# Semaphore ordering in the hand-synchronised mixer kernel: norm-2 squares, down-projection PSUM hand-off, and wait consumption on SP and PE

A Trainium2 kernel in raw Bass, reviewed for correctness before it was run.

## The reference

~~~python
import jax, jax.numpy as jnp
from jax import lax
import numpy as np
D_MODEL = 1024
BATCH = 1
SEQ = 1024
DEPTH = 1
BRANCH_WIDTH = D_MODEL // 2
HEAD_DIM = 64
N_BRANCH = 4
CONV_WIDTH_A = BRANCH_WIDTH
CONV_K = 3
NSA_HEADS = BRANCH_WIDTH // HEAD_DIM
NSA_KV_GROUPS = 2
NSA_REP = NSA_HEADS // NSA_KV_GROUPS
NSA_WIDTH = NSA_HEADS * HEAD_DIM
KV_WIDTH = NSA_KV_GROUPS * HEAD_DIM
CMP_BLOCK = 32
CMP_STRIDE = 16
SLC_BLOCK = 64
SLC_TOPN = 16
WIN = 512
Q_BLOCK = 128
NEG = -1e30
FORCE = 1e6
POOL_WINDOWS = (2, 4, 8, 16)
POOL_GROUPS = len(POOL_WINDOWS)
POOL_GROUP_DIM = BRANCH_WIDTH // POOL_GROUPS
POOL_WIDTH = BRANCH_WIDTH
SGU_CHUNK = 128
SGU_GROUPS = 4
SGU_WIDTH = BRANCH_WIDTH
SGU_GROUP_DIM = SGU_WIDTH // SGU_GROUPS
D_FF = 2816
FF_CONV_K = 3
RMS_EPS = 1e-6
IN_SPLITS = (CONV_WIDTH_A, CONV_WIDTH_A, CONV_WIDTH_A, NSA_WIDTH, 6 * KV_WIDTH, 3 * NSA_HEADS,
             POOL_WIDTH, 2 * SGU_WIDTH, N_BRANCH * D_MODEL)
N_IN = sum(IN_SPLITS)
kernel_name = 'hybrid_gated_parallel_mixer'
def rms_norm(x, g, eps=RMS_EPS):
    xf = x.astype(jnp.float32)
    y = xf * lax.rsqrt(jnp.mean(xf * xf, axis=-1, keepdims=True) + eps)
    return (y * g.astype(jnp.float32)).astype(x.dtype)
def causal_dwconv(x, w):
    k, s = w.shape[0], x.shape[1]
    xp = jnp.pad(x, ((0, 0), (k - 1, 0), (0, 0)))
    return sum(w[j] * xp[:, j:j + s] for j in range(k))
def split_columns(z):
    offs, acc = [], 0
    for n in IN_SPLITS[:-1]:
        acc += n
        offs.append(acc)
    return jnp.split(z, offs, axis=-1)
def overlap_matrix(n_cmp, n_slc):
    cs = np.arange(n_cmp) * CMP_STRIDE
    ce = cs + CMP_BLOCK
    ss = np.arange(n_slc) * SLC_BLOCK
    se = ss + SLC_BLOCK
    ov = np.minimum(ce[:, None], se[None]) - np.maximum(cs[:, None], ss[None])
    return np.clip(ov, 0, None).astype(np.float32) / CMP_BLOCK
def nsa_mixer(q, kv, gates, qk_g, cmp_pe, cmp_w1, cmp_w2):
    b, s, _ = q.shape
    g_, r_, dk = NSA_KV_GROUPS, NSA_REP, HEAD_DIM
    q = rms_norm(q.reshape(b, s, g_, r_, dk), qk_g[0])
    kv = kv.reshape(b, s, 6, g_, dk)
    k_c, v_c, k_s, v_s, k_w, v_w = [kv[:, :, i] for i in range(6)]
    n_cmp = (s - CMP_BLOCK) // CMP_STRIDE + 1
    cidx = np.arange(n_cmp)[:, None] * CMP_STRIDE + np.arange(CMP_BLOCK)[None]
    def compress(t, j):
        blk = t[:, cidx] + cmp_pe[j][None, None, :, None, :]
        flat = blk.transpose(0, 1, 3, 2, 4).reshape(b, n_cmp, g_, CMP_BLOCK * dk)
        return jax.nn.silu(flat @ cmp_w1[j]) @ cmp_w2[j]
    kc = rms_norm(compress(k_c, 0), qk_g[1])
    vc = compress(v_c, 1)
    c_end = jnp.asarray(cidx[:, -1])
    n_slc = s // SLC_BLOCK
    top_n = min(SLC_TOPN, n_slc)
    ks = rms_norm(k_s, qk_g[2]).reshape(b, n_slc, SLC_BLOCK, g_, dk).transpose(0, 3, 1, 2, 4)
    vs = v_s.reshape(b, n_slc, SLC_BLOCK, g_, dk).transpose(0, 3, 1, 2, 4)
    ov = jnp.asarray(overlap_matrix(n_cmp, n_slc))
    pad = ((0, 0), (WIN, 0), (0, 0), (0, 0))
    kw = jnp.pad(rms_norm(k_w, qk_g[3]), pad)
    vw = jnp.pad(v_w, pad)
    scale = HEAD_DIM ** -0.5
    bi = jnp.arange(b)[:, None, None, None]
    gi = jnp.arange(g_)[None, None, :, None]
    jblk = jnp.arange(n_slc)
    def block(i):
        start = i * Q_BLOCK
        qb = lax.dynamic_slice_in_dim(q, start, Q_BLOCK, axis=1)
        t = start + jnp.arange(Q_BLOCK)
        sc = jnp.einsum('bqgrd,bngd->bqgrn', qb, kc).astype(jnp.float32) * scale
        cval = c_end[None, :] <= t[:, None]
        pc = jax.nn.softmax(jnp.where(cval[None, :, None, None, :], sc, NEG), axis=-1)
        pc = pc * jnp.any(cval, axis=-1)[None, :, None, None, None]
        o_c = jnp.einsum('bqgrn,bngd->bqgrd', pc.astype(vc.dtype), vc)
        imp = jnp.einsum('bqgrn,nj->bqgj', pc, ov)
        jt = (t // SLC_BLOCK)[:, None]
        future = jblk[None, :] > jt
        forced = (jblk[None, :] == 0) | (jblk[None, :] == jt) | (jblk[None, :] == jt - 1)
        imp = jnp.where(forced[None, :, None, :], FORCE, jnp.where(future[None, :, None, :], NEG, imp))
        _, idx = lax.top_k(imp, top_n)
        ksel = ks[bi, gi, idx].reshape(b, Q_BLOCK, g_, top_n * SLC_BLOCK, dk)
        vsel = vs[bi, gi, idx].reshape(b, Q_BLOCK, g_, top_n * SLC_BLOCK, dk)
        kpos = (idx[..., None] * SLC_BLOCK + jnp.arange(SLC_BLOCK)).reshape(b, Q_BLOCK, g_, top_n * SLC_BLOCK)
        ss_ = jnp.einsum('bqgrd,bqgkd->bqgrk', qb, ksel).astype(jnp.float32) * scale
        smask = (kpos <= t[None, :, None, None])[:, :, :, None, :]
        ps = jax.nn.softmax(jnp.where(smask, ss_, NEG), axis=-1)
        o_s = jnp.einsum('bqgrk,bqgkd->bqgrd', ps.astype(vsel.dtype), vsel)
        kwb = lax.dynamic_slice_in_dim(kw, start, Q_BLOCK + WIN, axis=1)
        vwb = lax.dynamic_slice_in_dim(vw, start, Q_BLOCK + WIN, axis=1)
        kp = start - WIN + jnp.arange(Q_BLOCK + WIN)
        wmask = (kp[None, :] <= t[:, None]) & (kp[None, :] > t[:, None] - WIN) & (kp[None, :] >= 0)
        sw = jnp.einsum('bqgrd,bkgd->bqgrk', qb, kwb).astype(jnp.float32) * scale
        pw = jax.nn.softmax(jnp.where(wmask[None, :, None, None, :], sw, NEG), axis=-1)
        o_w = jnp.einsum('bqgrk,bkgd->bqgrd', pw.astype(vwb.dtype), vwb)
        return o_c, o_s, o_w
    o_c, o_s, o_w = lax.map(block, jnp.arange(s // Q_BLOCK))
    def unblock(o):
        return o.transpose(1, 0, 2, 3, 4, 5).reshape(b, s, NSA_HEADS, dk)
    gt = jax.nn.sigmoid(gates.reshape(b, s, NSA_HEADS, 3))
    o = gt[..., 0:1] * unblock(o_c) + gt[..., 1:2] * unblock(o_s) + gt[..., 2:3] * unblock(o_w)
    return o.reshape(b, s, NSA_WIDTH)
def pool_mixer(p, w_pool, scale):
    b, s, c = p.shape
    maxw = max(POOL_WINDOWS)
    cs = jnp.pad(jnp.cumsum(p.astype(jnp.float32), axis=1), ((0, 0), (maxw, 0), (0, 0)))
    cnt = jnp.arange(1, s + 1).astype(jnp.float32)
    groups = []
    for gi, w in enumerate(POOL_WINDOWS):
        c0, c1 = gi * POOL_GROUP_DIM, (gi + 1) * POOL_GROUP_DIM
        wsum = cs[:, maxw:, c0:c1] - cs[:, maxw - w:maxw - w + s, c0:c1]
        groups.append(wsum / jnp.minimum(cnt, float(w))[None, :, None])
    pooled = jnp.concatenate(groups, axis=-1).astype(p.dtype) - p
    y = jnp.einsum('bsgc,gcd->bsgd', pooled.reshape(b, s, POOL_GROUPS, POOL_GROUP_DIM), w_pool)
    return y.reshape(b, s, c) * scale
def spatial_gating(z, norm_g, w_s, b_s):
    b, s, _ = z.shape
    z = jax.nn.gelu(z, approximate=False)
    u, v = jnp.split(z, 2, axis=-1)
    v = rms_norm(v, norm_g).reshape(b, s // SGU_CHUNK, SGU_CHUNK, SGU_GROUPS, SGU_GROUP_DIM)
    w = w_s * jnp.tril(jnp.ones((SGU_CHUNK, SGU_CHUNK), w_s.dtype))
    mixed = jnp.einsum('gts,bnsgc->bntgc', w, v) + b_s.T[None, None, :, :, None]
    return u * mixed.reshape(b, s, SGU_WIDTH)
def setup_inputs(seed: int = 0) -> dict:
    key = jax.random.key(seed)
    k = jax.random.split(key, 20)
    f32 = jnp.float32
    nrm = lambda kk, shape: jax.random.normal(kk, shape, f32)
    L = DEPTH
    return {
        'x': nrm(k[0], (BATCH, SEQ, D_MODEL)),
        'norm1_g': 1.0 + 0.1 * nrm(k[1], (L, D_MODEL)),
        'w_in': nrm(k[2], (L, D_MODEL, N_IN)) * D_MODEL ** -0.5,
        'conv_a_w': nrm(k[3], (L, CONV_K, CONV_WIDTH_A)) * CONV_K ** -0.5,
        'qk_norm_g': 1.0 + 0.1 * nrm(k[4], (L, 4, HEAD_DIM)),
        'cmp_pe': 0.5 * nrm(k[5], (L, 2, CMP_BLOCK, HEAD_DIM)),
        'cmp_w1': nrm(k[6], (L, 2, CMP_BLOCK * HEAD_DIM, HEAD_DIM)) * (CMP_BLOCK * HEAD_DIM) ** -0.5,
        'cmp_w2': nrm(k[7], (L, 2, HEAD_DIM, HEAD_DIM)) * HEAD_DIM ** -0.5,
        'pool_w': nrm(k[8], (L, POOL_GROUPS, POOL_GROUP_DIM, POOL_GROUP_DIM)) * POOL_GROUP_DIM ** -0.5,
        'pool_scale': 1.0 + 0.1 * nrm(k[9], (L, POOL_WIDTH)),
        'sgu_norm_g': 1.0 + 0.1 * nrm(k[10], (L, SGU_WIDTH)),
        'sgu_w': nrm(k[11], (L, SGU_GROUPS, SGU_CHUNK, SGU_CHUNK)) * SGU_CHUNK ** -0.5,
        'sgu_b': 1.0 + 0.1 * nrm(k[12], (L, SGU_GROUPS, SGU_CHUNK)),
        'w_branch': nrm(k[13], (L, N_BRANCH, BRANCH_WIDTH, D_MODEL)) * BRANCH_WIDTH ** -0.5,
        'w_o': nrm(k[14], (L, D_MODEL, D_MODEL)) * D_MODEL ** -0.5,
        'norm2_g': 1.0 + 0.1 * nrm(k[15], (L, D_MODEL)),
        'w_up': nrm(k[16], (L, D_MODEL, 2 * D_FF)) * D_MODEL ** -0.5,
        'conv_ff_w': nrm(k[17], (L, FF_CONV_K, D_FF)) * FF_CONV_K ** -0.5,
        'w_down': nrm(k[18], (L, D_FF, D_MODEL)) * D_FF ** -0.5,
    }
def reference(x, norm1_g, w_in, conv_a_w, qk_norm_g, cmp_pe, cmp_w1, cmp_w2, pool_w, pool_scale,
              sgu_norm_g, sgu_w, sgu_b, w_branch, w_o, norm2_g, w_up, conv_ff_w, w_down):
    b, s, d = x.shape
    for l in range(DEPTH):
        h = rms_norm(x, norm1_g[l])
        a_b, a_c, a_x, q, kv, nsa_g, pool_in, sgu_in, merge_g = split_columns(h @ w_in[l])
        out_a = a_b * causal_dwconv(a_c * a_x, conv_a_w[l])
        out_b = nsa_mixer(q, kv, nsa_g, qk_norm_g[l], cmp_pe[l], cmp_w1[l], cmp_w2[l])
        out_c = pool_mixer(pool_in, pool_w[l], pool_scale[l])
        out_d = spatial_gating(sgu_in, sgu_norm_g[l], sgu_w[l], sgu_b[l])
        gm = jax.nn.sigmoid(merge_g.reshape(b, s, N_BRANCH, d))
        merged = (gm[:, :, 0] * (out_a @ w_branch[l, 0]) + gm[:, :, 1] * (out_b @ w_branch[l, 1])
                  + gm[:, :, 2] * (out_c @ w_branch[l, 2]) + gm[:, :, 3] * (out_d @ w_branch[l, 3]))
        x = x + merged @ w_o[l]
        h2 = rms_norm(x, norm2_g[l])
        gate, up = jnp.split(h2 @ w_up[l], 2, axis=-1)
        x = x + (jax.nn.silu(causal_dwconv(gate, conv_ff_w[l])) * up) @ w_down[l]
    return x
_drawn_inputs = setup_inputs
def setup_inputs(seed=0):
    import zlib
    import numpy as np
    out = dict(_drawn_inputs(seed))
    spreads = {}
    factors = {'qk_norm_g': 8.0, 'sgu_norm_g': 2.76}
    for name, (base, spread) in spreads.items():
        noise = np.random.default_rng([zlib.crc32(name.encode()), seed]).standard_normal(out[name].shape)
        drawn = base * np.exp(spread * noise) if base else spread * noise
        out[name] = __import__('jax').numpy.asarray(drawn.astype(out[name].dtype))
    for name, factor in factors.items():
        out[name] = (out[name] * factor).astype(out[name].dtype)
    return out
~~~

## The kernel before

This version failed with a data race:

~~~text
RaceCondition: Single-core race (core 0)
WRITE(xv2_114) without proper synchronization with prior op WRITE(xv2_114) which is Activation instruction #788, but this WRITE is only synchronized with Activation instructions through #787.
Prior Instruction I-2431 : ACT Activation wait:S[x2_done]>=1 out=[dt.float32@xv2_114_set+1024:[[2048, 128], [1, 1024]], dt.float32@ssq_132_set:[[8, 128], [1, 1]]] in=[dt.float32@x2_81_set:[[8192, 128], [1, 1024]], 0, 1, 0] func=ActivationFunctionType.Square  update:S[sq_done]++1
Current Instruction I-2433 : ACT Activation wait:S[x2_done]>=2 out=[dt.float32@xv2_114_set+1024:[[2048, 128], [1, 1024]], dt.float32@ssq_132_set+1:[[8, 128], [1, 1]]] in=[dt.float32@x2_81_set+1024:[[8192, 128], [1, 1024]], 0, 1, 0] func=ActivationFunctionType.Square  update:S[sq_done]++1
~~~

Parts that the change does not touch are left out, as marked.

~~~python
from contextlib import ExitStack
import numpy as np
import concourse.bass as bass
from concourse import mybir
ALU = mybir.AluOpType
ACT = mybir.ActivationFunctionType
F32 = mybir.dt.float32
F32R = mybir.dt.float32r
BF16 = mybir.dt.bfloat16
AX = mybir.AxisListType.X
P = 128
S = 1024
DM = 1024
BW = 512
HD = 64
GROUPS = 2
REP = 4
N_BRANCH = 4
CMP_STRIDE = 16
CMP_BLOCK = 32
WIN = 512
D_FF = 2816
EPS = 1e-6
NEG = -1e30
POOL_WINDOWS = (2, 4, 8, 16)
TT = S // P
KT = DM // P
BK = BW // P
FT = D_FF // P
HALF = 512
NCMP = (S - CMP_BLOCK) // CMP_STRIDE + 1
CW = NCMP + 1
L16 = CMP_BLOCK // 2
KV = GROUPS * HD
COL_CONV = 0
COL_Q = 3 * BW
COL_KV = COL_Q + BW
COL_GATE = COL_KV + 6 * KV
COL_POOL = COL_GATE + 3 * GROUPS * REP
COL_SGU = COL_POOL + BW
COL_MERGE = COL_SGU + 2 * BW
QW = REP * HD
GW = 3 * REP
PW = QW + 6 * HD + GW
SPLITS = 7
CHAIN_TURN = 8 * TT + 11 + 3 * TT + 1
C_G1, C_G2, C_CA = 0, KT, 2 * KT
C_CF = C_CA + 3 * BK
C_PS = C_CF + 3 * FT
CHAN = C_PS + BK
SBUF_BASE = 16512
KB = 1024
# ... lines 53 to 68 left out
STAGES = (("merge1", 16, 16), ("conv", 12, 12), ("merge0", 16, 16), ("pool", 4, 4), ("v", 4, 0), ("merge2", 16, 16),
          ("u", 4, 4), ("merge3", 16, 16), ("wo", 8, 0), ("ff", 2 * FT, 2 * FT))
PIECE = {name: sum(n for _, n, _ in STAGES[:i]) for i, (name, _, _) in enumerate(STAGES)}
CHUNK = {name: sum(n for _, _, n in STAGES[:i]) for i, (name, _, _) in enumerate(STAGES)}
# ... lines 73 to 99 left out
def build(nc, x, norm1_g, w_in, conv_a_w, qk_norm_g, cmp_pe, cmp_w1, cmp_w2, pool_w, pool_scale,
          sgu_norm_g, sgu_w, sgu_b, w_branch, w_o, norm2_g, w_up, conv_ff_w, w_down, out):
    tasks, steps, unit_of, UNITS = attention_steps()
    NT = len(tasks)
    SS = NT * REP
    with ExitStack() as ctx:
        def place(name, at_kb, shape, dt):
            return nc.alloc_sbuf_tensor_at(name, shape, dt, offset=SBUF_BASE + int(at_kb * KB))
        def sem(name):
            return ctx.enter_context(nc.semaphore(name))
# ... lines 110 to 182 left out
        def small(name, shape, dt=F32):
            n = int(np.prod(shape[1:])) * (2 if dt == BF16 else 4)
            t = place(name, cur[0], shape, dt)
            cur[0] += -(-n // 32) * 32 / KB
# ... lines 187 to 218 left out
        bank = ctx.enter_context(nc.psum_tensor("bank", [P, 8, HALF], F32))
# ... lines 220 to 226 left out
        consts_made = sem("consts_made")
        sq_done = sem("sq_done")
        xa_done = sem("xa_done")
        xr_done = sem("xr_done")
# ... lines 231 to 312 left out
        d_mm = sem("d_mm")
        d_done = sem("d_done")
        out_done = sem("out_done")
        passed = sem("passed")
        dve_chain = sem("dve_chain")
        w_in_k = w_in[0].rearrange("(k p) n -> p k n", p=P)
# ... lines 319 to 330 left out
        RAW_AT = {0: 16, 2: 48, 4: 80, 1: 16, 3: 48, 5: 80}
        block = ctx.enter_context(nc.Block())
        @block.sync
        def _(sp):
            sp.dma_start(x_in[:, 0, :], x[0, 0:P, :]).then_inc(x_loaded[0], 16)
            for at, src, n in ((C_G1, norm1_g[0], KT), (C_G2, norm2_g[0], KT), (C_CA, conv_a_w[0].rearrange("j c -> (j c)"), 3 * BK),
                               (C_CF, conv_ff_w[0].rearrange("j c -> (j c)"), 3 * FT), (C_PS, pool_scale[0], BK)):
                sp.dma_start(chan_rows[at:at + n, :], src.rearrange("(k p) -> k p", p=P)).then_inc(const_loaded, 16)
            for j in range(2):
                sp.dma_start(pe_rows[j * L16:(j + 1) * L16, :].rearrange("l (h d) -> l h d", h=2),
                             cmp_pe[0, j].rearrange("(h l) d -> l h d", h=2)).then_inc(const_loaded, 16)
            for t in range(1, TT):
                sp.dma_start(x_in[:, t, :], x[0, t * P:(t + 1) * P, :]).then_inc(x_loaded[t], 16)
            sp.dma_start(gains[:, :, :].rearrange("p a d -> p (a d)"),
                         qk_norm_g[0].rearrange("a d -> (a d)").partition_broadcast(P)).then_inc(const2_loaded, 16)
            sp.dma_start(w2[:, :, :], cmp_w2[0].rearrange("j d e -> d j e")).then_inc(const2_loaded, 16)
            with sp.Fori(0, GROUPS) as g:
                q0 = sp.snap(g * QW + COL_Q)
                kv0 = sp.snap(g * HD)
                ga0 = sp.snap(g * GW + COL_GATE)
                for c in range(6):
                    after(sp, wpl_done, g * SPLITS, c - 1)
                    if c < 2:
                        sp.dma_start(raw_piece(c), w_in_k[:, 4 * c:4 * c + 4, bass.ds(q0, QW)]).then_inc(raw_loaded[c % 2], 16)
                    else:
                        for k in range(2):
                            kt = 2 * (c - 2) + k
                            cols = w_in[0, kt * P:(kt + 1) * P, COL_KV:COL_KV + 6 * KV].rearrange("p (j n) -> p j n", n=KV)
                            sp.dma_start(raw[:, c % 2, k * 6 * HD:(k + 1) * 6 * HD].rearrange("p (j n) -> p j n", j=6),
                                         cols[:, :, bass.ds(kv0, HD)]).then_inc(raw_loaded[c % 2], 16)
                    if c == 0:
                        sp.dma_start(graw[:, :, :], w_in_k[:, :, bass.ds(ga0, GW)]).then_inc(graw_loaded, 16)
                sp.wait_ge(wpl_done, g * SPLITS + SPLITS)
            def load(m, slot, dst, src):
                sp.wait_ge(pl_done, m + 1)
                sp.dma_start(dst, src).then_inc(piece_loaded[slot], 16)
            def ring_piece(slot, k=KT):
                return raw[:, slot, 0:k * P].rearrange("p (k n) -> p k n", k=k)
            def load_merge(b, turn, m0):
                g0 = [sp_value((turn * 2 + a) * P + (COL_MERGE + b * DM)) for a in range(2)]
                y0 = [sp_value((turn * 2 + a) * P) for a in range(2)]
                wb = w_branch[0, b].rearrange("(k p) n -> p k n", p=P)
                for a in range(2):
                    load(turn * 4 + (m0 + 2 * a), 0, ring_piece(0), w_in_k[:, :, bass.ds(g0[a], P)])
                    load(turn * 4 + (m0 + 2 * a + 1), 1, ring_piece(1, BK), wb[:, :, bass.ds(y0[a], P)])
            def sp_value(v):
                return v if isinstance(v, int) else sp.snap(v)
            with sp.Fori(0, KT // 2) as t:
                load_merge(1, t, PIECE["merge1"])
            for c in range(3 * BK):
                col = (BW, 2 * BW, 0)[c % 3] + (c // 3) * P
                load(PIECE["conv"] + c, c % 2, ring_piece(c % 2), w_in_k[:, :, col:col + P])
            with sp.Fori(0, KT // 2) as t:
                load_merge(0, t, PIECE["merge0"])
            sp.dma_start(pool_w32[:, :, :], pool_w[0].rearrange("g c d -> c g d")).then_inc(poolw_loaded, 16)
            for c in range(BK):
                load(PIECE["pool"] + c, c % 2, ring_piece(c % 2), w_in_k[:, :, COL_POOL + c * P:COL_POOL + (c + 1) * P])
            for c in range(4):
                load(PIECE["v"] + c, c % 2, raw[:, c % 2, :].rearrange("p (k n) -> p k n", k=2),
                     w_in_k[:, 2 * c:2 * c + 2, COL_SGU + BW:COL_SGU + 2 * BW])
            with sp.Fori(0, KT // 2) as t:
                load_merge(2, t, PIECE["merge2"])
            for c in range(BK):
                load(PIECE["u"] + c, c % 2, ring_piece(c % 2), w_in_k[:, :, COL_SGU + c * P:COL_SGU + (c + 1) * P])
            with sp.Fori(0, KT // 2) as t:
                load_merge(3, t, PIECE["merge3"])
            for c in range(KT):
                load(PIECE["wo"] + c, c % 2, raw[:, c % 2, :], w_o[0, c * P:(c + 1) * P, :])
            for t in range(TT):
                sp.wait_ge(mgl_done, t + 1)
                sp.dma_start(x2[:, t, :], x[0, t * P:(t + 1) * P, :]).then_inc(x2_loaded, 16)
                sp.wait_ge(x2_loaded, 16 * (t + 1))
            with sp.Fori(0, FT // 2) as t:
                cols = [sp.snap((t * 2 + a) * P + up * D_FF) for a in range(2) for up in range(2)]
                rows = [sp.snap(t * (2 * P * DM) + a * P * DM) for a in range(2)]
                for c in range(4):
                    load(t * 4 + (PIECE["ff"] + c), c % 2, ring_piece(c % 2),
                         w_up[0].rearrange("(k p) n -> p k n", p=P)[:, :, bass.ds(cols[c], P)])
                for a in range(2):
                    sp.wait_ge(wdl_done, t * 2 + (a + 1))
                    sp.dma_start(wd_raw[:, a, :], w_down[0].rearrange("r n -> (r n)")[bass.ds(rows[a], P * DM)].rearrange("(p n) -> p n", p=P)).then_inc(wd_loaded[a], 16)
            for t in range(TT):
                sp.wait_ge(d_done, (FT // 2 - 1) * TT + t + 1)
                sp.dma_start(out[0, t * P:(t + 1) * P, :], x2[:, t, :]).then_inc(out_done, 16)
            sp.wait_ge(out_done, 16 * TT)
        @block.gpsimd
        def _(pool):
            nc.gpsimd.memset(ident[:, :], 0.0).then_inc(consts_made, 1)
            nc.gpsimd.memset(tri[:, :], 0.0).then_inc(consts_made, 1)
            nc.gpsimd.memset(wstart[:, :], 0.0).then_inc(consts_made, 1)
            nc.gpsimd.memset(cmask[:, :, :], 0.0).then_inc(consts_made, 1)
            nc.gpsimd.memset(any31[:, :], 1.0).then_inc(consts_made, 1)
            nc.gpsimd.memset(zc[:, :], 0.0).then_inc(consts_made, 1)
            pool.wait_ge(consts_made, 6)
            nc.gpsimd.affine_select(out=ident[:, :], in_=ident[:, :], compare_op=ALU.not_equal, fill=1.0,
                                    base=0, pattern=[[-1, P]], channel_multiplier=1).then_inc(consts_made, 1)
            nc.gpsimd.affine_select(out=tri[:, :], in_=tri[:, :], compare_op=ALU.is_ge, fill=NEG,
                                    base=0, pattern=[[-1, P]], channel_multiplier=1).then_inc(consts_made, 1)
            nc.gpsimd.affine_select(out=wstart[:, :], in_=wstart[:, :], compare_op=ALU.is_gt, fill=NEG,
                                    base=0, pattern=[[1, P]], channel_multiplier=-1).then_inc(consts_made, 1)
            nc.gpsimd.affine_select(out=cmask[:, :, :], in_=cmask[:, :, :], compare_op=ALU.is_ge, fill=NEG,
                                    base=1 - CMP_BLOCK, pattern=[[P, TT], [-CMP_STRIDE, CW]],
                                    channel_multiplier=1).then_inc(consts_made, 1)
            nc.gpsimd.affine_select(out=any31[:, :], in_=any31[:, :], compare_op=ALU.is_ge, fill=0.0,
                                    base=1 - CMP_BLOCK, pattern=[[0, 1]], channel_multiplier=1).then_inc(consts_made, 1)
            pool.wait_ge(consts_made, 11)
            nc.gpsimd.tensor_copy(identb[:, :], ident[:, :]).then_inc(consts_made, 1)
            with pool.Fori(0, GROUPS) as g:
                for n, (i, kind, k0, keys, blocks) in enumerate(tasks):
                    pool.wait_ge(wgt_done, g * NT + n + 1)
                    pool.sem_inc(passed, 1)
                    for r in range(REP):
                        p = {"slc": p_slc, "win": p_win, "cmp": p_cmp}[kind][:, r, 0:keys]
# ... lines 444 to 456 left out
        def _(act):
            for t in range(TT + 2):
                if t < TT:
                    act.wait_ge(x_loaded[t], 16)
                    nc.scalar.activation(junk[:, :], x_in[:, t, :], ACT.Square,
                                         accum_out=ssq[:, t:t + 1]).then_inc(sq_done, 1)
                    act.wait_ge(xa_done, t + 1)
                    nc.scalar.activation(xa[:, t % 2, 1:2], xa[:, t % 2, 0:1], ACT.Sqrt).then_inc(xr_done, 1)
# ... lines 465 to 474 left out
            with act.Fori(0, GROUPS) as g:
# ... lines 476 to 533 left out
                for n, r, units in steps:
                    if n < NT:
                        i, kind, k0, keys, blocks = tasks[n]
                        s = n * REP + r
                        act.wait_ge(nmx_done, g * SS + s + 1)
                        if r == 0 and n >= 3:
                            act.wait_ge(t_done, g * UNITS + unit_of[n - 3] + tasks[n - 3][4])
                        p = {"slc": p_slc, "win": p_win, "cmp": p_cmp}[kind][:, r, 0:keys]
# ... lines 542 to 555 left out
            def high(m, slot, dst, src):
                act.wait_ge(piece_loaded[slot], (m // 2) * 16 + 16 if isinstance(m, int) else m)
                nc.scalar.activation(dst, src, ACT.Copy).then_inc(ph_done, 1)
            def high_ring(turn, per, m, c, slot):
# ... lines 560 to 562 left out
            def merge(b, turn, m0, c0, t0, last=False):
                for a in range(2):
                    for p in (2 * a, 2 * a + 1):
                        if not (last and p == 3):
                            high_ring(turn, 4, m0 + p + 1, c0 + p + 1, (p + 1) % 2)
                        if p == 2 * a:
# ... lines 569 to 623 left out
                m, ck_ = PIECE["u"] + q, CHUNK["u"] + q
                high_ring(0, 4, m + 1, ck_ + 1, (q + 1) % 2)
                act.wait_ge(mm_done, 2 + ck_ + 1)
                nc.scalar.activation(sgu_u[:, q, :], flat[:, (ck_ % 4) * 1024:(ck_ % 4 + 1) * 1024], ACT.Gelu).then_inc(u_done, 1)
            act.wait_ge(swT_done, 1)
            nc.scalar.activation(sgu_wh[:, :, :], bank[:, 4, :].rearrange("p (g t) -> p g t", g=BK), ACT.Copy).then_inc(swh_done, 1)
            act.wait_ge(acc_done, 2 + 3 * KT)
            act.wait_ge(vn_done, TT)
            for t in range(TT + 1):
                if t < TT:
                    if t >= 2:
                        act.wait_ge(mix_mm, t - 1)
                    nc.scalar.activation(sgu_vh[:, t % 2, :], sgu_v[:, t, :], ACT.Copy).then_inc(vsh_done, 1)
                if t >= 1:
                    act.wait_ge(mix_done, t)
                    nc.scalar.activation(outb_h[:, :, (t - 1) * P:t * P], sgu_m[(t - 1) % 2][:, :, :], ACT.Copy).then_inc(obh_done, 1)
            act.wait_ge(mix_mm, TT)
            with act.Fori(0, KT // 2 - 1) as t:
                merge(3, t, PIECE["merge3"], CHUNK["merge3"], 3 * KT)
            merge(3, KT // 2 - 1, PIECE["merge3"], CHUNK["merge3"], 3 * KT, last=True)
            act.wait_ge(mm_done, 2 + CHUNK["ff"])
            for k in range(KT):
                act.wait_ge(acc_done, 2 + 3 * KT + k + 1)
                nc.scalar.activation(actT_h[:, k, :], merged[:, k, :], ACT.Copy).then_inc(mgh_done, 1)
                high(PIECE["wo"] + k, k % 2, wo_h[:, k, :], raw[:, k % 2, :])
            for tg in range(2):
                for t in range(4 * tg, 4 * tg + 4):
                    act.wait_ge(x2_done, t + 1)
                    nc.scalar.activation(xv2[:, 1, :, :].rearrange("p k n -> p (k n)"), x2[:, t, :], ACT.Square,
                                         accum_out=ssq[:, t:t + 1]).then_inc(sq_done, 1)
                act.wait_ge(xa_done, TT + tg + 1)
                nc.scalar.activation(x2a[:, 1, 4 * tg:4 * tg + 4], x2a[:, 0, 4 * tg:4 * tg + 4], ACT.Sqrt).then_inc(xr_done, 1)
            for t in range(TT):
                act.wait_ge(xv_done, TT + t + 1)
                nc.scalar.activation(actT_h[:, :, t * P:(t + 1) * P], xv2[:, t % 2, :, :], ACT.Copy).then_inc(xh_done, 1)
            high_ring(0, 4, PIECE["ff"], CHUNK["ff"], 0)
            def ff(turn, last=False):
                m0, c0 = PIECE["ff"], CHUNK["ff"]
                for a in range(2):
                    high_ring(turn, 4, m0 + 2 * a + 1, c0 + 2 * a + 1, 1)
                    act.wait_ge(mm_done, turn * 4 + (2 + c0 + 2 * a + 1))
                    nc.scalar.activation(ffg[:, a, 2:], flat[:, 0:1024], ACT.Copy).then_inc(gcopy_done, 1)
                    if a == 1:
                        for k in range(2):
                            act.wait_ge(wd_loaded[k], turn * 16 + 16)
                            if not (isinstance(turn, int) and turn == 0):
                                act.wait_ge(d_mm, turn * TT)
                            nc.scalar.activation(wd_h[:, k, :], wd_raw[:, k, :], ACT.Copy).then_inc(wdh_done, 1)
                    if not (last and a == 1):
                        high_ring(turn, 4, m0 + 2 * a + 2, c0 + 2 * a + 2, 0)
                    act.wait_ge(ffc_done, turn * 2 + (a + 1))
                    nc.scalar.activation(ffc[:, a, :], ffc[:, a, :], ACT.Silu).then_inc(silu_done, 1)
                    act.wait_ge(freed, turn * 4 + (4 + c0 + 2 * a + 2))
                    nc.scalar.activation(ffa_h[:, a, :], ffc[:, a, :], ACT.Copy).then_inc(ffh_done, 1)
            ff(0)
            with act.Fori(1, FT // 2 - 1) as t:
                ff(t)
            ff(FT // 2 - 1, last=True)
        @block.vector
        def _(dve):
            ch = Chain(dve, dve_chain)
            def inverse_root(a, root, y, t, n, root_done, count):
                dve.wait_ge(root_done, count)
                ch.link(nc.vector.reciprocal(y, root))
                ch.link(nc.vector.tensor_tensor(t, y, y, ALU.mult))
                ch.link(nc.vector.tensor_tensor(t, t, a, ALU.mult))
                ch.link(nc.vector.tensor_scalar(t, t, -0.5, 1.5, ALU.mult, ALU.add))
                ch.link(nc.vector.tensor_tensor(y, y, t, ALU.mult))
            dve.sem_inc(freed, 4)
            dve.sem_inc(pl_done, 2)
            dve.sem_inc(wdl_done, 2)
            dve.sem_inc(acc_done, 2)
            dve.wait_ge(chan_turned, 1)
            ch.link(nc.vector.tensor_copy(chan[:, :], bank[:, 6, 0:CHAN]))
            nc.vector.tensor_copy(peT[:, :, :], bank[:, 6, CHAN:CHAN + 2 * L16].rearrange("p (j l) -> p j l", j=2)).then_inc(chan_done, 1)
            for t in range(TT + 2):
                if t < TT:
                    dve.wait_ge(sq_done, t + 1)
                    xs = xa[:, t % 2, :]
                    nc.vector.tensor_scalar(xs[:, 0:1], ssq[:, t:t + 1], 1.0 / DM, EPS, ALU.mult, ALU.add).then_inc(xa_done, 1)
                    inverse_root(xs[:, 0:1], xs[:, 1:2], xs[:, 2:3], xs[:, 3:4], 1, xr_done, t + 1)
                    if t >= 2:
                        dve.wait_ge(xT_done, t - 1)
                    nc.vector.tensor_scalar(xn[:, t % 2, :], x_in[:, t, :], xs[:, 2:3], None, ALU.mult).then_inc(xn_done, 1)
                if 1 <= t <= TT:
                    dve.wait_ge(xT_done, t)
                    b = (t - 1) % 2
                    if t >= 3:
                        dve.wait_ge(xl_done, t - 2)
                    src = bank[:, 2 * b:2 * b + 2, :].rearrange("p b (k n) -> p (b k) n", n=P)
                    nc.vector.tensor_tensor(xv[:, b, :, :], src, chan[:, C_G1:C_G1 + KT].unsqueeze(2).broadcast_to([P, KT, P]),
                                            ALU.mult).then_inc(xv_done, 1)
                if t >= 2:
                    b = (t - 2) % 2
                    dve.wait_ge(xh_done, t - 1)
                    cols = slice((t - 2) * P, (t - 1) * P)
                    nc.vector.tensor_tensor(actT_l[:, :, cols], xv[:, b, :, :], actT_h[:, :, cols].bitcast(F32),
                                            ALU.subtract).then_inc(xl_done, 1)
            dve.wait_ge(const2_loaded, 32)
            ch.link(nc.vector.tensor_scalar(gains[:, 0, :], gains[:, 0, :], HD ** -0.5, None, ALU.mult))
            dve.wait_ge(consts_made, 6)
            ch.link(nc.vector.tensor_copy(vc_h[:, :], zc[0:CW, 0:HD]))
            ch.link(nc.vector.tensor_copy(vc_l[:, :], zc[0:CW, 0:HD]))
            with dve.Fori(0, GROUPS) as g:
# ... lines 728 to 781 left out
                def weights_of(n):
# ... lines 783 to 786 left out
                    gate = glog[:, i, :].rearrange("p (r b) -> p r b", b=3)[:, :, br]
                    if kind == "cmp" and i == 0:
                        ch.link(nc.vector.tensor_scalar(wtmp[:, :], wtmp[:, :], any31[:, 0:1], None, ALU.mult))
                    nc.vector.tensor_tensor(wgt[:, n % 3, :], wtmp[:, :], gate, ALU.mult).then_inc(wgt_done, 1)
                dve.wait_ge(gate_done, g + 1)
                u = 0
                for n, r, units in steps:
                    if n < NT:
# ... lines 795 to 797 left out
                        nc.vector.tensor_reduce(nmx[:, s % 8:s % 8 + 1], flat[:, (s % 2) * 1024:(s % 2) * 1024 + keys],
                                                AX, ALU.max, negate=True).then_inc(nmx_done, 1)
                    if r == 0 and 1 <= n <= NT:
                        weights_of(n - 1)
                    for old, j in units:
# ... lines 803 to 823 left out
            def merge(b, turn, m0, c0, t0, last=False):
                for a in range(2):
                    low_ring(turn, m0 + 2 * a + 1, 1)
                    if not (last and a == 1):
                        low_ring(turn, m0 + 2 * a + 2, 0)
                    dve.wait_ge(sig_done, turn * 2 + (t0 + a + 1))
# ... lines 830 to 885 left out
            for q, w in enumerate(POOL_WINDOWS):
# ... lines 887 to 891 left out
                if q == 0:
                    dve.sem_inc(freed, 1)
                else:
                    dve.sem_inc(freed, 1)
                cur_, shift, k = pool_p[:, q % 2, :], 1, 0
                while shift < w:
# ... lines 898 to 926 left out
            for q in range(BK):
                low_ring(0, PIECE["u"] + q + 1, (q + 1) % 2)
                dve.wait_ge(u_done, q + 1)
                dve.sem_inc(freed, 1)
            dve.wait_ge(swh_done, 1)
            nc.vector.tensor_tensor(sgu_wl[:, :, :], bank[:, 4, :].rearrange("p (g t) -> p g t", g=BK),
# ... lines 933 to 962 left out
            for tg in range(2):
                for t in range(4 * tg, 4 * tg + 4):
                    dve.wait_ge(x2_loaded, 16 * (t + 1))
                    dve.wait_ge(wo_mm, t + 1)
                    nc.vector.tensor_tensor(x2[:, t, :], x2[:, t, :], flat[:, (t % 4) * 1024:(t % 4 + 1) * 1024], ALU.add).then_inc(x2_done, 1)
                dve.wait_ge(sq_done, TT + 4 * tg + 4)
                some = slice(4 * tg, 4 * tg + 4)
                nc.vector.tensor_scalar(x2a[:, 0, some], ssq[:, some], 1.0 / DM, EPS, ALU.mult, ALU.add).then_inc(xa_done, 1)
# ... lines 971 to 992 left out
            def add_down(turn):
                for t in range(TT):
                    dve.wait_ge(d_mm, (turn - 1) * TT + (t + 1))
                    nc.vector.tensor_tensor(x2[:, t, :], x2[:, t, :], flat[:, (2 + t % 2) * 1024:(3 + t % 2) * 1024],
                                            ALU.add).then_inc(d_done, 1)
            def ff(turn, last=False):
                m0, c0 = PIECE["ff"], CHUNK["ff"]
                for a in range(2):
                    low_ring(turn, m0 + 2 * a + 1, 1)
                    dve.wait_ge(gcopy_done, turn * 2 + (a + 1))
                    dve.sem_inc(freed, 1)
                    g_, o_ = ffg[:, a, :], ffc[:, a, :]
                    taps = [chan[:, bass.ds(turn * 2 + (C_CF + j * FT + a), 1)] for j in range(3)]
                    if not (isinstance(turn, int) and turn == 0):
                        own(ffl_done, (turn - 1) * 2 + (a + 1))
                    ch.link(nc.vector.tensor_scalar(o_, g_[:, 0:S], taps[0], None, ALU.mult))
                    ch.link(nc.vector.scalar_tensor_tensor(o_, g_[:, 1:S + 1], taps[1], o_, ALU.mult, ALU.add))
                    nc.vector.scalar_tensor_tensor(o_, g_[:, 2:S + 2], taps[2], o_, ALU.mult, ALU.add).then_inc(ffc_done, 1)
                    if a == 0 and not (isinstance(turn, int) and turn == 0):
                        add_down(turn)
                    if a == 1:
                        for k in range(2):
                            dve.wait_ge(wdh_done, turn * 2 + (k + 1))
                            nc.vector.tensor_tensor(wd_l[:, k, :], wd_raw[:, k, :], wd_h[:, k, :].bitcast(F32),
                                                    ALU.subtract).then_inc(wdl_done, 1)
                    if not (last and a == 1):
                        low_ring(turn, m0 + 2 * a + 2, 0)
                    dve.wait_ge(silu_done, turn * 2 + (a + 1))
# ... lines 1021 to 1025 left out
            ch_base = ch.n
            with dve.Fori(1, FT // 2 - 1) as t:
                ch.enter(t - 1, 4)
                ff(t)
                ch.leave(FT // 2 - 2)
            ff(FT // 2 - 1, last=True)
            add_down(FT // 2)
        @block.tensor
        def _(pe):
# ... lines 1035 to 1048 left out
            with pe.Fori(0, GROUPS) as g:
# ... lines 1050 to 1058 left out
                for t in range(TT):
                    pe.wait_ge(xl_done, t + 1)
                    after(pe, pcopy_done, g * TT, t - 1)
                    A, B = bank[:, 2 * (t % 2), 0:QW], bank[:, 2 * (t % 2) + 1, 0:PW - QW]
# ... lines 1063 to 1087 left out
                pe.wait_ge(const2_loaded, 32)
                pe.sem_inc(passed, 1)
                for j in range(2):
                    ins = nc.tensor.matmul(bank[0:NCMP, 7, 256 + j * HD:256 + (j + 1) * HD], h1[:, j, 0:NCMP],
                                           w2[:, j, :], start=True, stop=True)
                ins.then_inc(c_pe, 1)
                pe.wait_ge(c_dve, g * 3 + 3)
                pe.sem_inc(passed, 1)
                for a in range(2):
                    ins = nc.tensor.transpose(bank[:, 4, a * CW:a * CW + NCMP],
# ... lines 1098 to 1100 left out
                def scores(n, r):
# ... lines 1102 to 1106 left out
                    for c in range(0, keys, HALF):
# ... lines 1108 to 1117 left out
                        else:
                            if kind == "win" and i >= WIN // P and c == 0:
                                masks.append((0, P, wstart[:, :]))
                            if c + w == keys:
                                masks.append((w - P, P, tri[:, :]))
                        nc.tensor.matmul(o, qrow, kh, start=True, stop=False)
                        ins = nc.tensor.matmul(o, qrow, kl, start=False, stop=not masks)
                        for m, (at, mw, mask) in enumerate(masks):
                            ins = nc.tensor.matmul(flat[:, base + c + at:base + c + at + mw], identb[:, :], mask,
                                                   start=False, stop=m == len(masks) - 1)
                    ins.then_inc(s_done, 1)
                def turn(u, old, j):
                    kind = tasks[old][1]
                    after(pe, ptl_done, g * UNITS, u - 1)
                    if j == 0:
                        pe.wait_ge(scaled, g * SS + old * REP + REP)
                    pe.sem_inc(passed, 1)
                    nr = CW if kind == "cmp" else P
                    p = {"slc": p_slc, "win": p_win, "cmp": p_cmp}[kind]
                    for r in range(REP):
                        ins = nc.tensor.transpose(bank[0:nr, 4 + u % 2, r * P:(r + 1) * P],
                                                  p[:, r, j * P:j * P + nr], ident[:, :])
                    ins.then_inc(t_done, 1)
                def values(u, old, j):
                    i, kind, k0, keys, blocks = tasks[old]
                    pe.wait_ge(ptl_done, g * UNITS + u + 1)
                    if kind == "slc" and j == 0:
                        after(pe, ol_done, g * TT, i - 1)
                    if kind == "cmp":
                        nr, vh, vl = CW, vc_h[:, :], vc_l[:, :]
                    else:
                        ty = 0 if kind == "slc" else 1
                        nr, vh, vl = P, v_h[:, ty, k0 // P + j, :], v_l[:, ty, k0 // P + j, :]
                    o = bank[0:HD, 6 + i % 2, :]
                    nc.tensor.matmul(o, vh, pT_h[0:nr, u % 2, :], start=kind == "slc" and j == 0, stop=False)
                    nc.tensor.matmul(o, vh, pT_l[0:nr, u % 2, :], start=False, stop=False)
                    nc.tensor.matmul(o, vl, pT_h[0:nr, u % 2, :], start=False, stop=kind == "cmp").then_inc(pv_done, 1)
                u, waiting = 0, None
                for n, r, units in steps:
                    if n < NT:
                        scores(n, r)
                    for old, j in units:
                        turn(u, old, j)
                        if waiting:
                            values(*waiting)
                        waiting = (u, old, j)
                        if tasks[old][1] == "cmp":
                            values(*waiting)
                            waiting = None
                        u += 1
                pe.wait_ge(exp_done, g * SS + SS)
                pe.wait_ge(ol_done, g * TT + TT)
            def product(k_tiles, wh, wl, ah, al, out_bank):
                for h in range(2):
                    cols = slice(h * HALF, (h + 1) * HALF)
                    for k in range(k_tiles):
                        o = bank[:, out_bank + h, :]
                        nc.tensor.matmul(o, wh(k), ah[:, k, cols], start=k == 0, stop=False)
                        nc.tensor.matmul(o, wh(k), al[:, k, cols], start=False, stop=False)
# ... lines 1177 to 1183 left out
            def merge(turn, m0, c0, branch_ready):
                for a in range(2):
# ... lines 1186 to 1188 left out
                    chunk(turn, m0 + 2 * a + 1, c0 + 2 * a + 1, 1, BK, outb_h, outb_l, 2 * a + 1)
            pe.sem_inc(mm_done, 2)
            with pe.Fori(0, KT // 2) as t:
                merge(t, PIECE["merge1"], CHUNK["merge1"], 0)
# ... lines 1193 to 1252 left out
            for tg in range(2):
                for k in range(KT):
# ... lines 1255 to 1259 left out
                    for tl in range(4):
                        t = 4 * tg + tl
                        if tg == 1 and k == 0:
                            pe.wait_ge(x2_done, tl + 1)
                        mh, ml = (a[:, k, t * P:(t + 1) * P] for a in (actT_h, actT_l))
                        o = [bank[:, 2 * tl + h, :] for h in range(2)]
                        w = [[a[:, k, h * HALF:(h + 1) * HALF] for h in range(2)] for a in (wo_h, wo_l)]
                        first, last = k == 0, k == KT - 1
                        for h in range(2):
                            nc.tensor.matmul(o[h], mh, w[0][h], start=first, stop=False)
                        for h in range(2):
                            nc.tensor.matmul(o[h], mh, w[1][h], start=False, stop=False)
                        for h in range(2):
                            ins = nc.tensor.matmul(o[h], ml, w[0][h], start=False, stop=last)
                        if last:
                            ins.then_inc(wo_mm, 1)
            for t in range(TT):
                pe.wait_ge(xn_done, TT + t + 1)
                pe.wait_ge(x2_done, min(t + 5, TT))
                if t >= 2:
                    pe.wait_ge(xv_done, TT + t - 1)
                for k in range(KT):
                    ins = nc.tensor.transpose(bank[:, 2 * (t % 2) + k // 4, (k % 4) * P:(k % 4 + 1) * P],
                                              xn2[:, t % 2, k * P:(k + 1) * P], ident[:, :])
                ins.then_inc(xT_done, 1)
            pe.wait_ge(xl_done, 2 * TT)
            def down(turn):
                pe.wait_ge(ffl_done, turn * 2)
                pe.wait_ge(wdl_done, turn * 2 + 2)
                for t in range(TT):
                    if t >= 2:
                        pe.wait_ge(d_done, (turn - 1) * TT + (t - 1))
                    elif not (isinstance(turn, int) and turn == 1):
                        pe.wait_ge(d_done, (turn - 1) * TT + (t - 1))
                    o = [bank[:, 4 + 2 * (t % 2) + h, :] for h in range(2)]
                    for k in range(2):
                        ah, al = (a[:, k, t * P:(t + 1) * P] for a in (ffa_h, ffa_l))
                        for n, (av, w) in enumerate(((ah, wd_h), (ah, wd_l), (al, wd_h))):
                            for h in range(2):
                                ins = nc.tensor.matmul(o[h], av, w[:, k, h * HALF:(h + 1) * HALF],
                                                       start=k == 0 and n == 0, stop=k == 1 and n == 2)
                    ins.then_inc(d_mm, 1)
            def ff(turn):
                m0, c0 = PIECE["ff"], CHUNK["ff"]
                for c in range(4):
                    if not (isinstance(turn, int) and turn == 0 and c < 2):
                        pe.wait_ge(freed, turn * 4 + (4 + c0 + c - 1))
                    chunk(turn, m0 + c, c0 + c, c % 2, KT, actT_h, actT_l, c % 2)
                    if c == 0 and not (isinstance(turn, int) and turn == 0):
                        down(turn)
            ff(0)
            with pe.Fori(1, FT // 2 - 1) as t:
                ff(t)
            ff(FT // 2 - 1)
            down(FT // 2)
_INS = ["x", "norm1_g", "w_in", "conv_a_w", "qk_norm_g", "cmp_pe", "cmp_w1", "cmp_w2", "pool_w", "pool_scale",
        "sgu_norm_g", "sgu_w", "sgu_b", "w_branch", "w_o", "norm2_g", "w_up", "conv_ff_w", "w_down"]
def kernel(**inputs):
    import concourse.bacc as bacc
    from concourse.bass_utils import run_bass_kernel_spmd as run
    nc = bacc.Bacc("TRN2", target_bir_lowering=False, num_devices=1)
    arrays, args = {}, []
    for name in _INS:
        a = np.ascontiguousarray(inputs[name])
        arrays[f"in_{name}"] = a
        args.append(nc.dram_tensor(f"in_{name}", a.shape, mybir.dt.from_np(a.dtype), kind="ExternalInput").ap())
    args.append(nc.dram_tensor("out_0", (1, S, DM), F32, kind="ExternalOutput").ap())
# ... lines 1327 to 1329 left out
~~~

## The change

The change orders the eight ScalarE Square passes of the second norm, which share one scratch half of `xv2`, by making each wait for the previous pass through `sq_done`. It biases `d_done` by two at the start, so that `down` on TensorE uses one wait formula for every turn and token tile and needs no special case for the first turn. The final output waits on SP are shifted by the same bias. Extra `sem_inc(passed, 1)` instructions make SP and PE take certain waits on an instruction of their own before the dependent DMA or matmul is issued.

~~~diff
--- before.py
+++ after.py
@@ -360,10 +360,12 @@
                                          cols[:, :, bass.ds(kv0, HD)]).then_inc(raw_loaded[c % 2], 16)
                     if c == 0:
                         sp.dma_start(graw[:, :, :], w_in_k[:, :, bass.ds(ga0, GW)]).then_inc(graw_loaded, 16)
                 sp.wait_ge(wpl_done, g * SPLITS + SPLITS)
+                sp.sem_inc(passed, 1)
             def load(m, slot, dst, src):
                 sp.wait_ge(pl_done, m + 1)
+                sp.sem_inc(passed, 1)
                 sp.dma_start(dst, src).then_inc(piece_loaded[slot], 16)
             def ring_piece(slot, k=KT):
                 return raw[:, slot, 0:k * P].rearrange("p (k n) -> p k n", k=k)
             def load_merge(b, turn, m0):
@@ -409,9 +411,9 @@
                 for a in range(2):
                     sp.wait_ge(wdl_done, t * 2 + (a + 1))
                     sp.dma_start(wd_raw[:, a, :], w_down[0].rearrange("r n -> (r n)")[bass.ds(rows[a], P * DM)].rearrange("(p n) -> p n", p=P)).then_inc(wd_loaded[a], 16)
             for t in range(TT):
-                sp.wait_ge(d_done, (FT // 2 - 1) * TT + t + 1)
+                sp.wait_ge(d_done, 2 + (FT // 2 - 1) * TT + t + 1)
                 sp.dma_start(out[0, t * P:(t + 1) * P, :], x2[:, t, :]).then_inc(out_done, 16)
             sp.wait_ge(out_done, 16 * TT)
         @block.gpsimd
         def _(pool):
@@ -648,8 +650,10 @@
                 high(PIECE["wo"] + k, k % 2, wo_h[:, k, :], raw[:, k % 2, :])
             for tg in range(2):
                 for t in range(4 * tg, 4 * tg + 4):
                     act.wait_ge(x2_done, t + 1)
+                    if t:
+                        act.wait_ge(sq_done, TT + t)
                     nc.scalar.activation(xv2[:, 1, :, :].rearrange("p k n -> p (k n)"), x2[:, t, :], ACT.Square,
                                          accum_out=ssq[:, t:t + 1]).then_inc(sq_done, 1)
                 act.wait_ge(xa_done, TT + tg + 1)
                 nc.scalar.activation(x2a[:, 1, 4 * tg:4 * tg + 4], x2a[:, 0, 4 * tg:4 * tg + 4], ACT.Sqrt).then_inc(xr_done, 1)
@@ -692,8 +696,9 @@
             dve.sem_inc(freed, 4)
             dve.sem_inc(pl_done, 2)
             dve.sem_inc(wdl_done, 2)
             dve.sem_inc(acc_done, 2)
+            dve.sem_inc(d_done, 2)
             dve.wait_ge(chan_turned, 1)
             ch.link(nc.vector.tensor_copy(chan[:, :], bank[:, 6, 0:CHAN]))
             nc.vector.tensor_copy(peT[:, :, :], bank[:, 6, CHAN:CHAN + 2 * L16].rearrange("p (j l) -> p j l", j=2)).then_inc(chan_done, 1)
             for t in range(TT + 2):
@@ -1144,8 +1149,9 @@
                     if kind == "slc" and j == 0:
                         after(pe, ol_done, g * TT, i - 1)
                     if kind == "cmp":
                         nr, vh, vl = CW, vc_h[:, :], vc_l[:, :]
+                        pe.sem_inc(passed, 1)
                     else:
                         ty = 0 if kind == "slc" else 1
                         nr, vh, vl = P, v_h[:, ty, k0 // P + j, :], v_l[:, ty, k0 // P + j, :]
                     o = bank[0:HD, 6 + i % 2, :]
@@ -1286,12 +1292,9 @@
             def down(turn):
                 pe.wait_ge(ffl_done, turn * 2)
                 pe.wait_ge(wdl_done, turn * 2 + 2)
                 for t in range(TT):
-                    if t >= 2:
-                        pe.wait_ge(d_done, (turn - 1) * TT + (t - 1))
-                    elif not (isinstance(turn, int) and turn == 1):
-                        pe.wait_ge(d_done, (turn - 1) * TT + (t - 1))
+                    pe.wait_ge(d_done, (turn - 1) * TT + (t + 1))
                     o = [bank[:, 4 + 2 * (t % 2) + h, :] for h in range(2)]
                     for k in range(2):
                         ah, al = (a[:, k, t * P:(t + 1) * P] for a in (ffa_h, ffa_l))
                         for n, (av, w) in enumerate(((ah, wd_h), (ah, wd_l), (al, wd_h))):
~~~

## The check

The check is the build for the chip, then a run in the instruction-level simulator with its race detector on. The run must end, and the outputs must be finite and agree with the reference within bounds. The ways it can end:

A. it passes
B. a data race: two accesses to the same memory (SBUF, PSUM or DRAM) that nothing orders, a PSUM bank conflict among them
C. a semaphore race: a wait that different increments can meet, or an increment or clear that is not ordered with a wait and can change what the wait sees
D. deadlock or hang: instructions wait on each other for ever, whether the build finds the cycle, the simulator stops, or the run times out
E. NaN or inf turns up in an output or on the way
F. wrong values: finite, but they differ from the reference by more than the check allows
G. a read of memory that was never written or still holds another tile's data, or an access out of bounds
H. the build refuses the kernel: no space, an operand or instruction that the hardware rules do not allow, or a check of the builder such as low-precision accumulation
I. the chip stops the program with an error

## The review, before the run

**The reported race.** All eight Squares write `xv2[:, 1, :, :]`, and the detector wants a semaphore even between two ScalarE writes.
- Phase 1 leaves `sq_done` at TT = 8. Square t raises it to 9 + t, so `act.wait_ge(sq_done, TT + t)` before Square t means exactly that Square t-1 has completed.
- `if t:` skips only t = 0, which the previous run accepted.
- ScalarE waits for its own earlier, already issued instruction, so this cannot deadlock.
- DVE waits for `TT + 4 * tg + 4` before it adds tiles 4 to 7 and before it overwrites `xv2`.
- The `ssq` columns are disjoint.

**`d_done` counts.** DVE adds 2 at the start, then 8 per `add_down` over turns 1 to 11, ending at 90.
- PE waits for `(turn - 1) * TT + (t + 1)`. With the bias this is (turn-1)*8 + t - 1 finished adds.
- Turn 1 has t=0 needing 1 and t=1 needing 2, both met by the bias. t=2 needs 3, which is add 0.
- Turn 2, t=0 needs 9, which is seven adds including t=6, the last reader of banks 4 and 5. t=1 needs 10, which is all eight.
- The old register form gave -1 and 0 on turn 1; that is gone.
- SP waits for 2 + 80 + t + 1, from 83 to 90, which are the adds of turn 11.
- No other `d_done` wait is visible.

**x2 accumulation.** An add in one turn rewrites the row of the previous turn on the same engine. It waits for `d_mm`, whose matmul waited for a `d_done` count that covers the earlier add. The order is transitive.

**Feed-forward weights.**
- `wdl_done` is 2 + 2·turn when `down(turn)` asks for `turn * 2 + 2`; the last request, 24, is met.
- ScalarE rewrites `wd_h` after `d_mm >= turn * TT`, and `wd_l` follows through `wdh_done`.
- `wd_raw` is reloaded after `wdl_done`, and DVE has by then waited for the ScalarE read.

**Feed-forward activations.**
- `ffc` is rewritten after `own(ffl_done, ...)`.
- `ffa_h` is rewritten after `freed`, which should come from the multiply that consumes the up chunk, and PE runs `down(turn)` before that chunk.
- Chunk 0 waits for the previous gate copy and chunk 1 for the previous multiply, so banks 0 to 3 are clean.
- `chan` tap columns, the offsets 0, 1, 2 into `ffg`, and the gate/up column order match the reference.

**Loop progress.** PE runs chunk 0, then `down(turn)`, then chunk 1. DVE needs the gate copy of chunk 0, then `d_mm`, then chunk 1. ScalarE prepares the ring ahead of both. SP needs only `pl_done` and `wdl_done`, which come from earlier pieces. No cycle was found.

**Chain.** There are four visible links per feed-forward turn and nine loop turns; `ch.enter(t - 1, 4)` and `ch.leave(FT // 2 - 2)` agree.

**Norm-2 banks.** Transpose t=0 uses banks 0 and 1 after `x2_done >= 5`, and t=1 uses 2 and 3 after 6. Later tiles wait for `xv_done`. PE drains on `xl_done` 16 before chunk 0.

**`passed`.** Nothing visible waits on it. Pool and PE already incremented it concurrently without complaint in the run that reached the old fault. SP and the cmp branch now add to it. The waits already blocked the same in-order queues, so no new cycle appears. In `load` the increment also puts the later `wd_raw` DMA behind the `pl_done` wait.

**Least trust.** The previous run stopped at the second Square, so the norm-2 tail and all of the feed-forward stage have not been exercised. DVE lines 971 to 992 (inverse root, `xn2`, `xv2`, perhaps the `ffg` pad) and 1021 to 1025 are not shown, nor is the SBUF placement with its aliases. A missed same-engine wait there would be another data race; a missing pad would read stale data. End-to-end values are also unconfirmed, although the hi/lo float32r products should be accurate.

Chances: A 0.62, B 0.16, C 0.04, D 0.04, E 0.02, F 0.07, G 0.02, H 0.02, I 0.01.

Forecast: A.

## The result

The version passed the check.

## Why

**The Squares of the second norm.** The earlier run decides this one. The detector stopped on two ScalarE writes of the same half of `xv2`, I-2431 and I-2433. Nothing told the second write that the first had completed, although both sit on one engine.

The new line `act.wait_ge(sq_done, TT + t)` closes that gap. The first norm leaves `sq_done` at 8. Before Square t the second norm has added at most t, so 8 + t is reached only when Square t-1 has completed. A threshold of `TT + t - 1` would have left the newest write uncovered, which is the same race. A threshold of `TT + t + 1` would have made ScalarE wait for an increment from the very instruction behind the wait, which is a hang. `if t:` drops only the first Square, which has no earlier write in this group.

**The bias on `d_done`.** DVE adds 2 at the start with `dve.sem_inc(d_done, 2)` and then 8 per `add_down`, over turns 1 to 11. The total is 90.

TensorE waits for `(turn - 1) * TT + (t + 1)`, which stands for (turn-1)·8 + t - 1 finished adds.
- On turn 1, tiles 0 and 1 need 1 and 2, which the bias gives. Tile 2 needs 3, the first add, which read banks 4 and 5.
- On turn 2, tile 0 needs 9, which is seven adds. The seventh is tile 6, the last reader of banks 4 and 5. Tile 1 needs 10, all eight adds, so banks 6 and 7 are free.

Without the bias, TensorE would stand at tile 0 of its first `down`, before the matmuls that raise `d_mm`. DVE stands in `add_down` on `d_mm`, before the add that raises `d_done`. Neither could move.

**The output on SP.** This waiter had to move together with the bias. It now waits for 83 to 90, so tile t leaves after its own add of turn 11. With the old 81 to 88, the DMA for tile t could start two adds early and read `x2` while DVE still had to write it.

**The old register form.** `down` inside the loop is called with a register. The test for an integer turn 1 therefore never matched, and the first trip would have waited for -1 and 0. What a wait on -1 does is not run: the earlier version stopped before this stage. The new formula never goes below 1.

**Accumulation in `x2`.** DVE rewrites a row each turn. It first waits for `d_mm`, and that matmul waited for at least (turn-1)·8 + t - 1 adds. The row's add of the turn before is number (turn-2)·8 + t + 1, six lower, so it is covered.

**Weights.** `down(turn)` asks for `turn * 2 + 2` on `wdl_done`. The bias of 2 plus two per finished turn gives exactly that, 24 at the end. ScalarE rewrites `wd_h` only after `act.wait_ge(d_mm, turn * TT)`.

**What stays open.** The pass does not tell which parts of the change were needed. The new `passed` increments on SP and TensorE have no run with only them removed. The earlier version was built and ran up to the Squares without them. That does not show whether the feed-forward stage would have run without them. The omitted lines of the norm tail and the feed-forward stage are vouched for by the pass alone.

## On a chip

No run on a chip is shown. The Trainium skill's page "ScalarE: Activation LUTs" gives `Sqrt` and `Exp` loose table budgets, and the printed code uses `Sqrt` (followed by one correction step in `inverse_root`), while the lines that would hold the softmax exponential are not printed; nothing shown says whether the simulator models those table errors. Timing is also open, since no measurement is shown.

## The review in hindsight

The forecast was right, and the counting decided it. The review took `sq_done` from 8 upward and found that the wait before Square t "means exactly that Square t-1 has completed". It then turned the `d_done` thresholds back into numbers of adds for turns 1, 2 and 11 and checked SP's last waits against the total of 90. It also noticed that the old form gave -1 on the first loop trip.

The remaining doubt was put in a sensible place. The earlier run had stopped at the second Square, so everything behind it was untested.

One small flaw is in the paragraph on `passed`. It says that the waits "already blocked the same in-order queues" and then that the increment "puts the later `wd_raw` DMA behind the `pl_done` wait". If the first holds, the second adds nothing. What the increments bring was left unsettled there, and the result does not settle it either.

## What to carry to other kernels

When a scratch output is written again by the same engine (TensorE's matmuls of one row tile, which complete in program order, apart), give the second write a wait on the first one's completion or an explicit drain before it: the earlier run here reported two ScalarE writes on one queue as a race. When a counter gets a starting bias, list every engine that waits on it and turn each threshold back into a number of finished operations for the first trip, the second trip and the last. A guard that tests for an integer turn does nothing when the loop passes a register, so evaluate the register form at the first trip too.
